# A change to a kernel

A Trainium2 kernel in raw Bass. Each change is traced through the code before it is run; then its result is given, and at the end why.

## The inputs

From the reference program:

~~~python
D_MODEL = 1024
BATCH = 1
SEQ = 512
DEPTH = 2
DEC_BATCH = 8
DEC_SEQ = 16
PAST_LEN = 256
CHUNK = 64
N_EVEN = (DEPTH + 1) // 2
N_ODD = DEPTH // 2
RMS_EPS = 1e-6
LN_EPS = 1e-5
CONF_DIM = 512
CONF_WIDTH = 31
SSD_HEADS = 8
SSD_HEAD_DIM = 64
SSD_DIM = SSD_HEADS * SSD_HEAD_DIM
SSD_STATE = 128
SSD_GROUPS = 2
SSD_CONV = 4
SSD_XBC = SSD_DIM + 2 * SSD_GROUPS * SSD_STATE
SSD_CHUNK = CHUNK
EV_PROJ = 2 * CONF_DIM + SSD_DIM + SSD_XBC + SSD_HEADS
EV_MIX = CONF_DIM + SSD_DIM
SC_DIM = 512
SC_WIDTH = 3
FOX_HEADS = 8
FOX_HEAD_DIM = 64
FOX_DIM = FOX_HEADS * FOX_HEAD_DIM
Q_BLOCK = 128
OD_PROJ = 3 * SC_DIM + 3 * FOX_DIM + FOX_HEADS
OD_MIX = SC_DIM + FOX_DIM
MEM_TOKENS = 256
MEM_HEADS = 4
MEM_HEAD_DIM = 128
MEM_DIM = MEM_HEADS * MEM_HEAD_DIM
FFN_DIM = -(-8 * D_MODEL // (3 * 256)) * 256
kernel_name = 'hybrid_stream_encoder_step'
~~~

The reference program's inputs, by name, type and shape:

~~~text
x_prompt: float32 [1, 512, 1024]
x_sample: float32 [8, 16, 1024]
state_conf_conv: float32 [1, 8, 30, 512]
state_ssd_conv: float32 [1, 8, 3, 1024]
state_ssd: float32 [1, 8, 8, 64, 128]
state_sconv: float32 [1, 8, 2, 512]
cache_fox_k: float32 [1, 8, 256, 8, 64]
cache_fox_v: float32 [1, 8, 256, 8, 64]
cache_fox_logf: float32 [1, 8, 256, 8]
cache_mem_k: float32 [2, 8, 256, 4, 128]
cache_mem_v: float32 [2, 8, 256, 4, 128]
mem_prompt: float32 [1, 256, 1024]
norm_mix_g: float32 [2, 1024]
norm_cross_g: float32 [2, 1024]
norm_mem_g: float32 [2, 1024]
norm_ffn_g: float32 [2, 1024]
ev_w_in: float32 [1, 1024, 2568]
ev_w_out: float32 [1, 1024, 1024]
conf_dw_w: float32 [1, 31, 512]
conf_dw_b: float32 [1, 512]
conf_ln_g: float32 [1, 512]
conf_ln_b: float32 [1, 512]
ssd_conv_w: float32 [1, 4, 1024]
ssd_conv_b: float32 [1, 1024]
ssd_dt_bias: float32 [1, 8]
ssd_a_log: float32 [1, 8]
ssd_d: float32 [1, 8]
ssd_norm_g: float32 [1, 512]
od_w_in: float32 [1, 1024, 3080]
od_w_out: float32 [1, 1024, 1024]
sconv_w: float32 [1, 3, 512]
fox_q_norm_g: float32 [1, 64]
fox_k_norm_g: float32 [1, 64]
fox_f_bias: float32 [1, 8]
xa_wq: float32 [2, 1024, 512]
xa_wk: float32 [2, 1024, 512]
xa_wv: float32 [2, 1024, 512]
xa_wo: float32 [2, 512, 1024]
xa_q_norm_g: float32 [2, 128]
xa_k_norm_g: float32 [2, 128]
ffn_w1: float32 [2, 1024, 2816]
ffn_w3: float32 [2, 1024, 2816]
ffn_w2: float32 [2, 2816, 1024]
~~~

## The kernel

This version passes the check below. Parts that the changes do not touch are left out, as marked.

~~~python
from contextlib import ExitStack
import numpy as np
import concourse.bass as bass
from concourse import mybir
F32 = mybir.dt.float32
F32R = mybir.dt.float32r
BF16 = mybir.dt.bfloat16
ALU = mybir.AluOpType
ACT = mybir.ActivationFunctionType
AX_X = mybir.AxisListType.X
P = 128
D = 1024
KD = D // P
SEQ, REQ, STEP = 512, 8, 16
NS = REQ * STEP
T = SEQ + NS
# ... lines 17 to 19 left out
HALF = KH // 2
# ... lines 21 to 26 left out
MH, MT = 4, 256
# ... lines 28 to 37 left out
RING = 4
WCH = 2048
LAYERS = 2
# ... lines 41 to 44 left out
for _n, _w in (("ident", P), ("ones", P), ("half", P), ("identb", P // 2), ("cmaskb", P // 2), ("lmaskb", P // 2),
               ("smaskb", P // 2), ("selb", 2 * P), ("hotb", NH), ("d8", NH), ("nd16", P), ("odd", 2),
               ("r16", P), ("m16", STEP)):
    _place(CONST, _n, _w)
EARLY = 2 * P
PAR = {}
for _n, _w in (("wdt", KD * NH), ("wf", KD * NH), ("mix0", KD), ("mix1", KD), ("cross0", KD), ("cross1", KD), ("mem0", KD), ("mem1", KD),
               ("ffn0", KD), ("ffn1", KD), ("cw", 4 * CW), ("cb", 4), ("lng", 4), ("lnb", 4),
               ("xw", KD * XW), ("xb", KD), ("gn", 4), ("sw", 4 * SW), ("fq", 1), ("fk", 1),
               ("xq0", 1), ("xq1", 1), ("xk0", 1), ("xk1", 1), ("dskip", 4),
               ("dtb", 1), ("alog", 1), ("fb", 1)):
    _place(PAR, _n, _w)
TILE = {}
for _n, _c in (("mk0", 4), ("mv0", 2), ("glu", 8), ("dtp", 1), ("mk1", 4), ("dt", 1), ("mv1", 2), ("xbc", 8),
               ("za", 2), ("tok", 1), ("zb", 2), ("evout", 8),
               ("q0", 4), ("xo0", 10), ("xt0", 2), ("wo0", 8), ("up0a", KH), ("down0a", 8), ("up0b", KH), ("down0b", 8),
               ("cgu", 8), ("fva", NCH - 1), ("fp", 1), ("fvb", 1), ("f", 1), ("gb", 4), ("fqk", 8),
               ("odout", 8),
               ("q1", 4), ("xo1", 10), ("xt1", 2), ("wo1", 8), ("up1a", KH), ("down1a", 8), ("up1b", KH), ("down1b", 8)):
# ... lines 64 to 70 stand in the diff
               + [(f"q1.{j}", 1) for j in range(4)] + [("ffn1", 8)]):
    _a, _m = _a + _c, _m + (_c == 0)
    APPLIED[_n] = _a
    if not _n.startswith("cross"):
        NORM.append((_c == 0, _m if _c == 0 else _a))
# ... lines 76 to 82 stand in the diff
        if _n == "var":
            USED.append(("conv", 3 + max(1, _k)))
        elif _n not in ADDS:
            USED.append(("summed", _s + _k + 1))
        elif _k > ADDS[_n]:
            USED.append(("summed", _s + 2))
        else:
            USED.append(("added", ADDED0[_n] + max(1, _k)))
    _s += {"mean": 1, "var": 1, "gn": 2, "evout": 0, "odout": 0, "wo0": 1, "wo1": 1, "down0b": 1}.get(_n, 2 if _n in ADDS else _c)
CHUNKS, CHUNK, PIECE0 = [], {}, {"_": 0}
def _chunks(name, count, width, ends):
    CHUNK[name] = len(CHUNKS)
    CHUNKS.extend(("w_" + name, i, width, ends(i)) for i in range(count))
def _pairs(tile):
    return lambda i: TILE0[tile] + 2 * i + 2
def _cross_ffn(l):
# ... lines 99 to 102 left out
    for half in "ab":
        for name in ("up" + l + half, "down" + l + half):
            PIECE0[name] = PIECE0["_"]
            count, width = (HALF, WCH) if name[0] == "u" else (KD, HALF * P)
# ... lines 107 to 118 left out
for _n, _c in (("cgu", 4), ("gb", 2), ("fqk", 4)):
# ... lines 120 to 123 left out
    _chunks(_n, _c, WCH, lambda i, p=PIECE0[_n]: -(p + 2 * i + 2))
# ... lines 125 to 144 left out
NX = 10
# ... lines 146 to 149 left out
def build(nc, dram):
    ctx = ExitStack()
    with ctx:
        def sb(name, shape):
            return ctx.enter_context(nc.sbuf_tensor(name, shape, F32))
        def sem(name):
            return ctx.enter_context(nc.semaphore(name))
        const = sb("const", [P, CONST["_"]])
        par = sb("par", [P, PAR["_"]])
# ... lines 159 to 163 left out
        def pr(name, i=0, rows=P):
            o = PAR[name][0] + i
            return par[0:rows, o:o + 1]
        x = sb("resid", [P, KD, T])
        with nc.sbuf_tensor("ring_split", [P, RING, WCH], F32R) as ring_r:
            pass
        ring = sb("ring", [P, RING, WCH])
        work = sb("work", [P, 4, T])
        sq = work[:, 0:2, :]
        with nc.sbuf_tensor("rstd_split", [P, 2, T], F32R) as rstd_r:
            pass
# ... lines 175 to 180 stand in the diff
        hot = ctx.enter_context(nc.sbuf_tensor("hot", [P, 2 * NH + 1 + P], F32R))
        csb = ctx.enter_context(nc.sbuf_tensor("cs_parts", [P, T], BF16))
        stats = sb("stats", [P, 2, 8])
        csend = sb("csend", [NH, NSEG])
        cdiag = sb("cdiag", [NH, NSEG, NH])
        decay = sb("decay", [P, NSEG, NH])
        toks = sb("toks", [P, 2, NCH, NH])
# ... lines 188 to 201 left out
        def overlay(name, at, *shape):
            with ExitStack() as over:
                if at:
                    over.enter_context(nc.sbuf_tensor(name + "_room", [P, at], F32))
                return over.enter_context(nc.sbuf_tensor(name, [P, *shape], F32R))
# ... lines 207 to 244 left out
        memx = arena[:, scan_room:scan_room + KD * MT].rearrange("p (k m) -> p k m", k=KD)
        acc = r(4, T)
        xbcc = r(KD, T)
        xbcc_at = r.at - KD * T
        memh = arena[:, xbcc_at:xbcc_at + LAYERS * KD * MT].rearrange("p (l k m) -> p l k m", l=LAYERS, k=KD)
        hT = r(512)
# ... lines 251 to 256 stand in the diff
        Lm = r(NH, P)
        Pm = [r(NH, P)]
        ysc = r(4, P)
        yrun = r(4 * P)
        brun = r(2, 256)
# ... lines 262 to 347 left out
        fP = [a.rearrange("p a b -> p (a b)").rearrange("p (e m) -> p e m", e=2) for a in (mkT[:, 0], mv[:, 0])]
# ... lines 349 to 353 left out
        G = [ctx.enter_context(nc.psum_tensor(f"G{i}", [P, 1024], F32)) for i in range(2)]
        S = ctx.enter_context(nc.psum_tensor("S", [P, 2, 512], F32))
        Q = ctx.enter_context(nc.psum_tensor("Q", [P, 2, 512], F32))
        QF = Q[:, :, :].rearrange("p a b -> p (a b)")
        HT = T // 2
        GF = [G[i][:, 512 - HT:512 + HT] for i in range(2)]
        fox_S = [S, G[0][:, :].rearrange("p (e m) -> p e m", e=2)]
        scan_X, scan_Y, scan_O, scan_S = G[0][:, 0:512], G[0][:, 512:1024], G[1][:, 0:512], G[1][:, 512:1024]
        scan_CB, scan_B, scan_E = Q[:, 0, 0:256], scan_X[:, 0:256], Q[:, 1, :]
        SF = S[:, :, :].rearrange("p a b -> p (a b)")[:, 512 - HT:512 + HT]
        def odout_out(i):
            return SF if i == 1 else GF[i % 2]
        assert TILE0["odout"] % 2 == 0
        fox_V = [G[1][:, 0:512], G[1][:, 512:1024]]
        high, split = sem("high"), sem("split")
        od_rows_hi, od_rows, od_high, od_split = map(sem, ("od_rows_hi", "od_rows", "od_high", "od_split"))
# ... lines 370 to 375 stand in the diff
        ones_in, const_in, par_in, mem_in, pads_in = map(
            sem, ("ones_in", "const_in", "par_in", "mem_in", "pads_in"))
        x_in = [sem(f"x_in{i}") for i in range(KD // 2)]
        chunk_in = [sem(f"chunk_in{i}") for i in range(RING)]
        tile_done = sem("tile_done")
        read = [sem(f"read{i}") for i in range(2)]
        S_done, Q_done = sem("S_done"), sem("Q_done")
        S_read = [sem(f"S_read{i}") for i in range(2)]
        Q_read = [sem(f"Q_read{i}") for i in range(2)]
        act_self, dve_self = sem("act_self"), sem("dve_self")
        sq_ready, sq_used = sem("sq_ready"), sem("sq_used")
        added = sem("added")
        stat_read, rstd_ready = sem("stat_read"), sem("rstd_ready")
        applied = sem("applied")
        mk_applied, pool_self = sem("mk_applied"), sem("pool_self")
        small_ready, outs = sem("small_ready"), sem("outs")
        conv, xconv, xbc_done = sem("conv"), sem("xconv"), sem("xbc_done")
        mixed, conv_added, h_free, early_outs = map(sem, ("mixed", "conv_added", "h_free", "early_outs"))
        dt_abs, dt_log, cs_ready, de_ready = map(sem, ("dt_abs", "dt_log", "cs_ready", "de_ready"))
        state_in, gated, gn_squared, gn_added = map(sem, ("state_in", "gated", "gn_squared", "gn_added"))
        scan_x, scan_b, scan_l, scan_e, scan_y, scan_s, scan_run = map(
            sem, ("scan_x", "scan_b", "scan_l", "scan_e", "scan_y", "scan_s", "scan_run"))
        btok_ready, lm_ready, ee_ready, run_off = map(sem, ("btok_ready", "lm_ready", "ee_ready", "run_off"))
        xdt_ready, xdte_ready, pm_ready, y_read, state_ready = map(
            sem, ("xdt_ready", "xdte_ready", "pm_ready", "y_read", "state_ready"))
        skip_ready, crun_ready, run_decayed, run_state, run_added = map(
            sem, ("skip_ready", "crun_ready", "run_decayed", "run_state", "run_added"))
        forget_ready, run_zero, run_ready = map(
            sem, ("forget_ready", "run_zero", "run_ready"))
        fox_done, fox_neg, fox_exp, fox_norm = map(sem, ("fox_done", "fox_neg", "fox_exp", "fox_norm"))
        turn_done, turn_read, value_done, value_read = map(
            sem, ("turn_done", "turn_read", "value_done", "value_read"))
        neg_ready, prob_ready, qblk_ready = map(sem, ("neg_ready", "prob_ready", "qblk_ready"))
        keys_in = [sem(f"keys_in{i}") for i in range(2)]
        values_in = [sem(f"values_in{i}") for i in range(2)]
        xcache_in = [sem(f"xcache_in{i}") for i in range(4)]
        sc_out = sem("sc_out")
        sc_in, flog_in, f_abs, f_log, f_ready, gbc = map(
            sem, ("sc_in", "flog_in", "f_abs", "f_log", "f_ready", "gbc"))
# ... lines 415 to 418 left out
        def tile_wait(eng, n):
            eng.wait_ge(tile_done, n + 1)
        def read_wait(eng, n):
            eng.wait_ge(read[n % 2], n // 2 + 1)
# ... lines 423 to 426 left out
        def piece(name, u, s):
# ... lines 428 to 431 left out
            KT = src.shape[1]
# ... lines 433 to 443 left out
        def _(sp):
# ... lines 445 to 447 left out
            def load(c, idx, free):
                array, _, width, _ = CHUNKS[c]
                if free is not None:
                    done, count = free
# ... lines 452 to 454 left out
            def slot_free(c):
                if c < RING:
                    return None
                count = CHUNKS[c - RING][3]
# ... lines 459 to 472 left out
            while c < len(CHUNKS):
                name, idx = CHUNKS[c][0][2:], CHUNKS[c][1]
                if name.startswith(("up", "down")):
                    count = HALF if name[0] == "u" else KD
# ... lines 477 to 483 left out
                    for u in range(loops * RING, count):
                        load(c + u, slice(u, u + 1), slot_free(c + u))
                    c += count
                else:
                    if c == CHUNK["fqk"]:
                        short_conv_states()
                    load(c, slice(idx, idx + 1), slot_free(c))
                    c += 1
        @block.gpsimd
        def _(pool):
# ... lines 494 to 501 left out
                pool.dma_start(aglu[:, j, CPROMPT:].rearrange("p (r t) -> p r t", r=REQ)[:, :, 0:CW - 1],
                               dram["conf_state"][:, j]).then_inc(pads_in, 16)
            for j in range(KD):
                pool.dma_start(xbcp[:, j, XPROMPT:].rearrange("p (r t) -> p r t", r=REQ)[:, :, 0:XW - 1],
                               dram["xbc_state"][:, j]).then_inc(pads_in, 16)
# ... lines 507 to 514 stand in the diff
            memory_keys(0)
            pool.wait_ge(pads_in, 16 * 12)
            for j in range(4):
                read_wait(pool, TILE0["glu"] + 2 * j + 1)
                store(dram["o_conf_p"][:, j], aglu[:, j, SEQ:SEQ + CW - 1], early=True)
                store(dram["o_conf_s"][:, j], aglu[:, j, CPROMPT:].rearrange(
                    "p (r t) -> p r t", r=REQ)[:, :, STEP:], early=True)
            memory_keys(1)
            for j in range(KD):
# ... lines 524 to 528 left out
                read_wait(pool, xbc_tile(j))
# ... lines 530 to 533 left out
            pool.wait_ge(mk_applied, LAYERS * MH)
            store(dram["o_mk"], mkT[:, :, :, :])
            read_wait(pool, TILE0["mv1"])
            read_wait(pool, TILE0["mv1"] + 1)
# ... lines 538 to 548 left out
            def cross_caches(l, pairs, after, values_after=None):
                tile_wait(pool, after)
# ... lines 551 to 604 left out
            tile_wait(pool, TILE0["fqk"] + 7)
            fox_keys(0)
            fox_values(0)
            for c in range(NCH):
                read_wait(pool, fv_tile(c))
# ... lines 610 to 613 left out
            pool.wait_ge(applied, APPLIED["fqk.7"])
# ... lines 615 to 626 left out
            for j in range(KD):
                read_wait(pool, TILE0["down1b"] + j)
# ... lines 629 to 632 left out
        def _(pe):
            nsq, nready, nstat = [0], [0], [0]
            nS, nQ = [0, 0], [0, 0]
            def mm(out, lhsT, rhs, start, stop, **kw):
                return nc.tensor.matmul(out, lhsT, rhs, start=start, stop=stop, **kw)
            def chunk(c):
                pe.wait_ge(chunk_in[c % RING], 16 * (c // RING + 1))
                return c % RING
# ... lines 641 to 652 stand in the diff
                    if width > 512:
                        m = mm(out[:, 512:width], w, rhs(k)[:, 512:width], first, last)
                    if halfway is not None and k == KT // 2 - 1:
                        m.then_inc(halfway, 1)
                m.then_inc(tile_done, 1)
            def split_product(n, slot, p, KT, rhs, weights="up", before=None, normed=None, start=0, stop=True):
# ... lines 659 to 662 left out
                for k in range(KT):
                    if normed is not None:
                        pe.wait_ge(applied, normed + k)
                    for wpart, xpart in ((0, 0), (0, 1), (1, 0)):
                        w = split_weights(weights, slot, wpart)[:, k * P:(k + 1) * P]
                        for f in range(2):
                            fr = slice(f * HT, (f + 1) * HT)
                            m = mm(out[:, fr], w, (rhs[xpart][k] if start is None else rhs[:, xpart, start + k, :])[:, fr],
                                   k == 0 and not start and wpart + xpart == 0,
                                   stop and k == KT - 1 and wpart == 1)
# ... lines 673 to 675 left out
            def stat(k, tiles, ones, width=T, src=None):
                if k == 0:
                    pe.wait_ge(stat_read, nstat[0])
                    for b in range(2):
                        pe.wait_ge(Q_read[b], nQ[b])
                    nstat[0] += 1
                if src is None:
                    pe.wait_ge(sq_ready, nready[0] + 1)
                    src = sq[:, nready[0] % 2, :]
                    nready[0] += 1
                wide = min(512, width)
                m = mm(QF[:, 0:wide], ones, src[:, 0:wide], k == 0, k == tiles - 1)
                if width > 512:
                    m = mm(QF[:, 512:width], ones, src[:, 512:width], k == 0, k == tiles - 1)
                m.then_inc(sq_used, 1)
# ... lines 691 to 697 left out
            ones, ident = cst("ones"), cst("ident")
            def projections(name, tiles, KT, rhs, cols=256, after=None, norm=None):
                normed = APPLIED[norm] - KD + 1 if norm else None
                for n in range(tiles):
                    if n % 2 == 0:
                        s = chunk(CHUNK[name] + n // 2)
                    project(TILE0[name] + n, s, n % 2 * P, KT, rhs, cols=cols, normed=None if n else normed)
                    if after:
                        after(n)
            def residual_stat(name, width=T):
                pe.wait_ge(added, ADDED0[name] + KD - 2)
                nready[0] += KD - 1
                stat(0, 2, ones, width, src=rstd[:, nstat[0] % 2, :])
                stat(1, 2, ones, width)
            def narrow(n, wname, rows_of):
                out = begin(n)
                pe.wait_ge(par_in if wname == "wdt" else wf_ready, 16 if wname == "wdt" else 1)
                for k in range(KD):
                    q, o = k % 4, PAR[wname][0] + k * NH
                    rows, w = slice(32 * q, 32 * q + 32), par[:, o:o + 32]
                    mm(out[rows, 0:512], w, rows_of[:, k, 0:512], k < 4, k >= 4, tile_position=(0, 32 * q))
                    m = mm(out[rows, 512:T], w, rows_of[:, k, 512:T], k < 4, k >= 4, tile_position=(0, 32 * q))
                m.then_inc(tile_done, 1)
            def narrow_sum(n, n_parts, parts):
                out = begin(n)
                read_wait(pe, n_parts)
# ... lines 724 to 755 stand in the diff
            memory_keys(0)
            memory_values(0)
            projections("glu", 8, KD, rows(h), norm="mix0")
            narrow(TILE0["dtp"], "wdt", h)
            memory_keys(1)
            narrow_sum(TILE0["dt"], TILE0["dtp"], dt_parts)
            memory_values(1)
            projections("xbc", 8, KD, rows(h), after=lambda n: n == 5 and conv_stat(3))
            s = chunk(CHUNK["z"])
            for n in range(2):
                project(z_tile(n), s, n % 2 * P, KD, rows(h))
            nready[0] += 4
# ... lines 768 to 783 left out
            def scan_ahead(c):
                fr = slice(c * P, (c + 1) * P)
# ... lines 786 to 793 left out
                for gr in range(2):
                    pe.wait_ge(lm_ready, 2 * c - 1 + gr if c else 0)
                    o = S[:, gr, :].rearrange("p (h l) -> p h l", h=4)
                    mm(o, cstb("identb"), mask.unsqueeze(1).broadcast_to([P, 4, P]), True, False,
                       skip_group_check=True)
                    mm(o, csb[0:CSK, fr], hotb[:, NH + 4 * gr:NH + 4 * gr + 4].unsqueeze(2).broadcast_to([CSK, 4, P]),
                       False, False, skip_group_check=True)
# ... lines 801 to 813 left out
            def scan_outputs(c):
                fr, b = slice(c * P, (c + 1) * P), c % 2
# ... lines 816 to 823 left out
                for j in range(4):
                    mm(scan_Y[:, j * P:(j + 1) * P], skip[:, j, :], xbcc[:, j, fr], j == 0, False,
                       skip_group_check=True)
# ... lines 827 to 907 left out
            for i in range(2, 8):
# ... lines 909 to 912 left out
                for k in range(KD):
                    if i == 2:
                        pe.wait_ge(ev_rows, k + 1)
                    for part, (w, rhs) in enumerate(((w_hi, ev_hi), (w_hi, ev_lo), (w_lo, ev_hi))):
                        for f in range(2):
                            fr = slice(f * HT, (f + 1) * HT)
# ... lines 919 to 922 left out
            def cross_and_ffn(l):
# ... lines 924 to 928 left out
                for n in range(4):
                    split_product(TILE0[f"q{l}"] + n, n % 2, PIECE0[f"q{l}"] + n, KD, hq[l], f"q{l}", start=None,
                                  normed=None if n else APPLIED[f"cross{l}"] - KD + 1)
# ... lines 932 to 1003 left out
                def output_half(n, f):
# ... lines 1005 to 1007 left out
                    fr = slice(f * HT, (f + 1) * HT)
# ... lines 1009 to 1023 left out
                for half in "ab":
                    t0, p0 = TILE0[f"up{l}{half}"], PIECE0[f"up{l}{half}"]
                    first = APPLIED[f"ffn{l}"] - KD + 1 if half == "a" else None
# ... lines 1027 to 1046 left out
            def token_sums():
                total = rstd[:, nstat[0] % 2, :]
# ... lines 1049 to 1051 left out
                for c in range(NCH):
                    m = mm(Q[:, 1, 256 + c:257 + c], total[:, c * P:(c + 1) * P], ones[:, 0:1], True, True,
                           skip_group_check=True)
                m.then_inc(rtok_done, 1)
            def frame_major_split(n, c):
                out = begin(n)
                pe.wait_ge(fv_split, 4)
                for k in range(KD):
                    for xpart in range(2):
                        mm(out[:, 0:512], hs[:, xpart, k, c * P:(c + 1) * P], fv_hi[:, k, :], k + xpart == 0, False,
                           skip_group_check=True)
# ... lines 1063 to 1091 left out
            def fox_scores(it):
# ... lines 1093 to 1096 left out
                if kind == "prompt":
                    fr = slice(qt * P, (qt + 1) * P)
                    pe.wait_ge(applied, APPLIED[f"fqk.{2 * j + 1}"])
                    for a in range(0, w, 256):
                        z = min(a + 256, w)
                        for e in range(2):
                            half = slice(64 * e, 64 * e + 64)
                            mm(slot[:, e, a:z], fqk[half, j, fr], fqk[half, 4 + j, a:z], a == 0, False,
                               skip_group_check=True)
                    pe.wait_ge(forget_ready, 1)
                    for e in range(2):
                        fs, hh = slice(64 * e, 64 * e + 32 + NH), NH + 2 * j + e
                        mm(slot[:, e, 0:w], hot[fs, hh:hh + 1].broadcast_to([32 + NH, P]), forget[fs, 0:w],
                           False, False, skip_group_check=True)
                    for e in range(2):
                        fs, hh = slice(64 * e, 64 * e + 32 + NH), 2 * j + e
                        mm(slot[:, e, 0:w], forget[fs, fr], hot[fs, hh:hh + 1].broadcast_to([32 + NH, w]),
                           False, False, skip_group_check=True)
                    for e in range(2):
                        m = mm(slot[:, e, qt * P:w], cstb("identb"), cstb("cmaskb"), False, True,
                               skip_group_check=True)
                else:
# ... lines 1119 to 1130 left out
                    for i in range(2):
                        rq = 2 * p + i
                        mm(slot[:, i, 0:w], hot[fs, 2 * NH + 1:2 * NH + 1 + P], run_forget[fs, rq % 4, :], False, False,
                           skip_group_check=True)
                        mm(slot[:, i, 0:w], run_query[fs, rq % 4, :], hot[fs, 2 * NH:2 * NH + 1].broadcast_to([32 + NH, w]),
                           False, False, skip_group_check=True)
                        m = mm(slot[:, i, PAST:w], cst("r16", STEP), cst("m16", STEP), False, True,
                               skip_group_check=True)
# ... lines 1139 to 1182 left out
            def odout_tile(i, ks):
# ... lines 1184 to 1188 left out
                for k in ks:
                    for part, (w, rhs) in enumerate(((w_hi, od_hi), (w_hi, od_lo), (w_lo, od_hi))):
                        for f in range(2):
                            fr = slice(f * HT, (f + 1) * HT)
# ... lines 1193 to 1220 left out
        def _(act):
            nsq, nsum, nstat, nself = [0], [0], [0], [0]
            def A(*a, **k):
                return nc.scalar.activation(*a, **k)
            def own(ins):
                ins.then_inc(act_self, 1)
                nself[0] += 1
                act.wait_ge(act_self, nself[0])
            def square(src, width=T):
                if nsq[0] >= 2:
                    how, count = USED[nsq[0] - 2]
                    act.wait_ge({"summed": sq_used, "added": added, "conv": conv_added}[how], count)
                A(sq[:, nsq[0] % 2, 0:width], src, ACT.Square).then_inc(sq_ready, 1)
                nsq[0] += 1
            def sums(tiles):
                nsum[0] += tiles
                act.wait_ge(sq_used, nsum[0])
                m = nstat[0]
                if m >= 2:
                    by_pool, count = NORM[m - 2]
                    act.wait_ge(mk_applied if by_pool else applied, count)
                nstat[0] += 1
                return rstd[:, m % 2, :]
            def inv_std(tiles, scale, eps=0, width=T):
                r = sums(tiles)[:, 0:width]
                A(r, QF[:, 0:width], ACT.Ln, scale=scale, bias=small[:, eps:eps + 1]).then_inc(stat_read, 1)
                act.wait_ge(stat_read, nstat[0])
                A(r, r, ACT.Exp, scale=-0.5).then_inc(rstd_ready, 1)
            def log_exp_table():
                nc.scalar.preload_act_table_set("natural_log_exp_and_others")
            def residual_inv_std(tiles):
                inv_std(tiles, 1.0 / D)
            def evacuate(dst, n, func=ACT.Copy, width=T, out=G):
                tile_wait(act, n)
                A(dst, out[n % 2][:, 0:width], func).then_inc(read[n % 2], 1)
            def head_norms(dst, n0, tiles, scale, width=T, out=G, after=None, first=None, eps=0, last=None):
                for j in range(tiles):
                    evacuate(dst(j), n0 + j, width=width, out=out)
                    if after:
                        after(j)
                    read_wait(act, n0 + j)
                    square(dst(j), width)
                    if first and j == 0:
                        first()
                    if j:
                        inv_std(1, scale, eps, width)
                if last:
                    last()
                inv_std(1, scale, eps, width)
            def high_row(out, j, gain):
                A(out[0][j] if isinstance(out, list) else out[:, 0, j, :], x[:, j, :], ACT.Copy, scale=pr(gain, j)).then_inc(h_hi, 1)
            def high_part(name, u, s, done, count, i=0):
# ... lines 1273 to 1275 left out
                act.wait_ge(done, count)
                src, hi, _ = piece(name, u, s)
                A(hi, src, ACT.Copy).then_inc(high, 1)
            def residual_squares(name, each=None):
                for j in range(KD):
                    read_wait(act, TILE0[name] + j)
                    if each:
                        each(j)
                    square(x[:, j, :])
            log_exp_table()
            act.wait_ge(small_ready, 1)
# ... lines 1287 to 1302 stand in the diff
                    read_wait(act, t0 + 2 * (j - 2) + 1)
                evacuate(tmp[:, j % 2, :], t0 + 2 * j, ACT.Sigmoid)
            act.wait_ge(par_in, 16)
            evacuate(dt_parts, TILE0["dtp"])
            log_exp_table()
            memory(1)
            def xbc_rows(j):
                n = xbc_tile(j)
                tile_wait(act, n)
                a, b = padded(xbcp, j, XW - 1, XPROMPT, XREQ, XW - 1)
                A(a, G[n % 2][:, 0:SEQ], ACT.Copy)
                A(b, runs(G[n % 2][:, SEQ:T]), ACT.Copy).then_inc(read[n % 2], 1)
# ... lines 1315 to 1317 left out
            def z_gate(j):
                evacuate(zs[:, j, :], z_tile(j), ACT.Silu)
            act.wait_ge(dt_abs, 1)
            own(A(dtb[:, 2, :], dtb[:, 2, :], ACT.Exp, scale=-1.0))
            A(small[0:NH, 3:4], pr("alog", 0, NH), ACT.Exp)
            A(dtb[:, 2, :], dtb[:, 2, :], ACT.Ln, bias=small[0:NH, 2:3]).then_inc(dt_log, 1)
            act.wait_ge(applied, APPLIED["mem"])
# ... lines 1325 to 1329 left out
            A(r, QF[:, 0:T], ACT.Copy).then_inc(stat_read, 1)
            act.wait_ge(stat_read, nstat[0])
            A(r, r, ACT.Copy, scale=1.0 / CONF).then_inc(rstd_ready, 1)
            xbc_silu(2)
            xbc_rows(6)
            act.wait_ge(applied, APPLIED["mean"])
# ... lines 1336 to 1366 left out
            def chunk_squares(c):
                fr = slice(c * P, (c + 1) * P)
# ... lines 1369 to 1404 left out
                    tile_wait(act, TILE0["evout"] + i - 2)
# ... lines 1406 to 1415 left out
            def cross_and_ffn(l):
                act.wait_ge(outs, 16 * (ODD_OUTS if l else SCAN_OUTS))
                first = NX * l
                def exps(it):
# ... lines 1420 to 1423 left out
                    for sl in range(2):
                        m = A(xP[:, it % 3, sl, :], S[:, b, sl * MT:(sl + 1) * MT], ACT.Exp, scale=SCALE_X,
                              bias=stats[:, b, 2 + sl:3 + sl], accum_out=stats[:, b, 4 + sl:5 + sl])
# ... lines 1427 to 1446 left out
                head_norms(lambda j: xq[l][:, j, :], t0, 4, 1.0 / P, eps=5, out=GF,
                           after=beside_head,
                           last=lambda: exps(0))
# ... lines 1450 to 1589 left out
            for j in range(KD):
                if j < 6:
                    odout_high(j + 2)
                read_wait(act, TILE0["odout"] + j)
# ... lines 1594 to 1597 left out
        def _(dve):
            v = nc.vector
            nself, nnorm, nadd = [0], [0], [0]
            def own(ins):
                ins.then_inc(dve_self, 1)
                nself[0] += 1
                dve.wait_ge(dve_self, nself[0])
            def norm(pairs, gain, width=T):
                m = nnorm[0]
                dve.wait_ge(rstd_ready, m + 1)
                for j, (dst, src) in enumerate(pairs):
                    v.scalar_tensor_tensor(out=dst, in0=src, scalar=gain(j), in1=rstd[:, m % 2, 0:width],
                                           op0=ALU.mult, op1=ALU.mult).then_inc(applied, 1)
                nnorm[0] += 1
            def norm_x(name):
                norm([(h[:, k, :], x[:, k, :]) for k in range(KD)], lambda k: pr(name, k))
            def add_residual(name, after=None, total=None, out=G, special={}):
                for j in range(KD):
                    n = TILE0[name] + j
                    tile_wait(dve, n)
                    src = special.get(j, out[n % 2][:, 0:T])
                    v.tensor_tensor(x[:, j, :], x[:, j, :], src, ALU.add)\
                        .then_inc(read[n % 2], 1)
                    add_square(name, j, total=total)
                    if after:
                        after(j)
                add_square(name, KD, total=total)
            def add_square(name, j, width=T, total=None):
                if j < 2:
                    return
                m = nnorm[0]
                total = rstd[:, m % 2, 0:width] if total is None else total
# ... lines 1630 to 1636 stand in the diff
                    v.tensor_tensor(total, total, sq[:, (j - 1) % 2, 0:width], ALU.add).then_inc(added, 1)
                nadd[0] += 1
            def low_row(out, j, gain, rows):
                dve.wait_ge(h_hi, rows + j + 1)
                hi, lo = (out[part][j] if isinstance(out, list) else out[:, part, j, :] for part in range(2))
                v.scalar_tensor_tensor(out=lo, in0=x[:, j, :], scalar=pr(gain, j),
                                       in1=hi.bitcast(F32), op0=ALU.mult, op1=ALU.subtract)\
                    .then_inc(applied, 1)
# ... lines 1645 to 1647 left out
                v.tensor_tensor(lo, src, hi.bitcast(F32), ALU.subtract).then_inc(split, 1)
            v.memset(small[:, 0:1], 1e-6)
            v.memset(small[:, 1:2], 1e-5)
            v.memset(small[:, 5:6], 1e-12)
            v.memset(small[:, 2:3], 1.0).then_inc(small_ready, 1)
            v.memset(aglu[:, :, 0:CW - 1], 0.0)
# ... lines 1654 to 1680 stand in the diff
                v.tensor_scalar(dtb[:, 1, :], G[n % 2][0:NH, 0:T], pr("dtb", 0, NH), None, ALU.add)\
                    .then_inc(read[n % 2], 1)
                read_wait(dve, n)
                v.scalar_tensor_tensor(out=dtb[:, 2, :], in0=dtb[:, 1, :], scalar=-1.0, in1=dtb[:, 1, :],
                                       op0=ALU.mult, op1=ALU.max).then_inc(dt_abs, 1)
            def subtract_mean():
                m = nnorm[0]
                dve.wait_ge(rstd_ready, m + 1)
                for k in range(4):
                    v.tensor_tensor(acc[:, k, :], acc[:, k, :], rstd[:, m % 2, :], ALU.subtract)\
                        .then_inc(applied, 1)
                nnorm[0] += 1
            taps_done = [0]
            def conv_taps(count):
                for at in range(taps_done[0], taps_done[0] + count):
# ... lines 1696 to 1698 left out
                    tap = pr("cw", j * CW + w)
                    if w == 0:
                        ins = v.tensor_scalar(out, src, tap, pr("cb", j), ALU.mult, ALU.add)
                    else:
                        dve.wait_ge(conv, at - 1)
                        ins = v.scalar_tensor_tensor(out=out, in0=src, scalar=tap, in1=out,
# ... lines 1705 to 1709 left out
            for j in range(4):
                n = TILE0["glu"] + 2 * j
                read_wait(dve, n)
                tile_wait(dve, n + 1)
                a, b = padded(aglu, j, CW - 1, CPROMPT, CREQ, CW - 1)
                v.tensor_tensor(a, tmp[:, j % 2, 0:SEQ], G[(n + 1) % 2][:, 0:SEQ], ALU.mult)
                v.tensor_tensor(b, runs(tmp[:, j % 2, SEQ:T]), runs(G[(n + 1) % 2][:, SEQ:T]), ALU.mult)\
                    .then_inc(read[(n + 1) % 2], 1)
                read_wait(dve, n + 1)
# ... lines 1719 to 1721 left out
            def conv_sum(first, ready, part):
                m = nnorm[0]
                total = rstd[:, m % 2, :]
# ... lines 1725 to 1732 left out
            def decay_sums():
# ... lines 1734 to 1737 left out
                v.tensor_copy(hot[:, 2 * NH:2 * NH + 1], cst("ones")[:, 0:1])
# ... lines 1739 to 1756 left out
                for at, w, s0, ns in ((0, P, 0, 4), (SEQ, STEP, 4, REQ)):
                    seg = lambda row: dtb[:, row, at:at + w * ns].rearrange("p (s t) -> p s t", s=ns)
                    ins = v.tensor_tensor(seg(2), seg(3), csend[:, s0:s0 + ns].unsqueeze(2).broadcast_to([NH, ns, w]),
# ... lines 1760 to 1762 left out
            for j in range(KD):
# ... lines 1764 to 1772 left out
                for w in range(XW):
                    for i in range(2):
# ... lines 1775 to 1777 left out
                        else:
                            dve.wait_ge(xconv, done - 1)
                            ins = v.scalar_tensor_tensor(out=out[i], in0=src, scalar=pr("xw", j * XW + w),
# ... lines 1781 to 1794 left out
            def scan_inputs(c):
# ... lines 1796 to 1803 left out
                for gr in range(2):
                    dve.wait_ge(lm_ready, 2 * c + gr + 1)
                    ins = v.tensor_tensor(Pm[b][:, 4 * gr:4 * gr + 4, :], Lm[:, 4 * gr:4 * gr + 4, :],
# ... lines 1807 to 1809 left out
            def scan_results(c):
                fr, b = slice(c * P, (c + 1) * P), c % 2
# ... lines 1812 to 1858 left out
            def cross_and_ffn(l):
                dve.wait_ge(outs, 16 * (ODD_OUTS if l else SCAN_OUTS))
                own(v.memset(xqb[l], 0.0))
                first = NX * l
# ... lines 1863 to 1875 left out
                def normalise(it):
                    b, i = it % 2, first + it
                    dve.wait_ge(S_read[b], i // 2 + 1)
                    total = v.reciprocal(stats[:, b, 6:8], stats[:, b, 4:6])
# ... lines 1880 to 1886 left out
                def results(it):
# ... lines 1888 to 1890 left out
                    if it < 8:
# ... lines 1892 to 1895 left out
                        ins = v.tensor_tensor(lo, o, hi.bitcast(F32), ALU.subtract)
                    else:
                        b = it % 2
                        dve.wait_ge(prob_ready, first + it + 1)
                        ins = v.tensor_tensor(xov[l][:, b, :, :], o[:, 0:512].rearrange("p (s d) -> p s d", s=2),
                                              stats[:, b, 6:8].unsqueeze(2).broadcast_to([P, 2, MT]), ALU.mult)
                    ins.then_inc(read[n % 2], 1)
                def run_results(it):
                    n = TILE0[f"xt{l}"] + it - 8
                    tile_wait(dve, n)
                    for part in range(2):
                        for sl in range(2):
                            at = SEQ + (2 * (it - 8) + sl) * 2 * STEP
                            for odd in range(2):
# ... lines 1910 to 1916 left out
                                else:
                                    ins = v.tensor_tensor(lo, src, hi.bitcast(F32), ALU.subtract)
# ... lines 1919 to 1966 left out
                def gated_tile(j, n, silus, step=0):
                    at = bass.ds(step * (RING * T) + j * T, T)
                    raw, hi, lo = tmp[:, j % 2, :], gf[:, 0, at], gf[:, 1, at]
                    own = step * (3 * RING) + (nself[0] + 3 * j)
# ... lines 1971 to 2040 left out
            def forget_sums():
# ... lines 2042 to 2057 left out
                for at in (32, 96):
                    ins = v.tensor_tensor(forget[at:at + NH, :], fcp, forget[0:NH, :].bitcast(F32), ALU.subtract)
                ins.then_inc(forget_ready, 1)
            taps = [0]
            def short_conv(j):
                dve.wait_ge(sc_in, 16 * 4)
                read_wait(dve, TILE0["cgu"] + 2 * j + 1)
                for w in range(SW):
                    for i in range(2):
# ... lines 2067 to 2070 left out
                        else:
                            dve.wait_ge(gbc, taps[0] - 1)
                            ins = v.scalar_tensor_tensor(out=out, in0=src, scalar=pr("sw", j * SW + w), in1=out,
# ... lines 2074 to 2095 left out
            for j in range(4):
                ins = v.tensor_tensor(cacc[:, j, :], cacc[:, j, :], odd_std, ALU.mult)
# ... lines 2098 to 2170 left out
            def fox_results(it):
# ... lines 2172 to 2175 left out
                if kind == "prompt":
                    fr = slice(qt * P, (qt + 1) * P)
                    own(v.tensor_copy(fox_hi[:, j, fr], out[:, 0:P]))
                    ins = v.tensor_tensor(fox_lo[j // 2][:, j % 2, fr], out[:, 0:P], fox_hi[:, j, fr].bitcast(F32),
                                          ALU.subtract)
                else:
                    dve.wait_ge(fox_norm, it + 1)
                    ins = v.tensor_tensor(fov[:, j % 2, :, :], out[:, 0:2 * P].rearrange("p (i d) -> p i d", i=2),
                                          finv[:, j, :].unsqueeze(2).broadcast_to([P, 2, P]), ALU.mult)
                ins.then_inc(value_read, 1)
            def fox_run_results(it):
# ... lines 2187 to 2197 left out
                for e in range(2):
                    half = slice(64 * e, 64 * e + 64)
                    for a in range(2):
                        ins = v.tensor_tensor(new_rows(fox_lo[a][half]), srcs[e][:, 2 * a:2 * a + 2],
# ... lines 2202 to 2239 left out
def _weights(w, width=256):
# ... lines 2241 to 2377 left out
~~~

## The check

Each version is built for the chip and then run in the instruction-level simulator with its race detector on. The run must end, and the outputs must be finite and agree with the reference within bounds. A version can fail by a data race, a semaphore race, a deadlock, NaN or inf, wrong values, a read of memory that it has not written, or a refusal by the build. The simulator fills memory that was never written with NaN and refuses most reads of bytes that still belong to an earlier tile. The race detector takes semaphore waits and drains, with what follows from them, as order. Queue order serves between TensorE's matmuls and transposes, except in the row-tile case below; on another engine it does not order a compute instruction's write after an earlier compute instruction's read, whatever the distance. It also counts as data races, when nothing orders them, two engines on one PSUM bank and 32-partition quadrant, reads included; two matmuls from different row tiles of one tiling mode into one bank and quadrant; and two Pool instructions in which different Q7 cores both read or both write the same 16 partitions, the cores being counted from each operand's start partition. A wait on an engine's compute instruction covers its earlier compute instructions. Most reads of SBUF or PSUM bytes last written under another tensor's name are refused, padding included.

## Change 1, to the kernel above

~~~diff
--- before.py
+++ after.py
@@ -64,7 +64,7 @@
     _place(TILE, _n, _c)
 TILE0 = {k: v[0] for k, v in TILE.items() if k != "_"}
 APPLIED, NORM, _a, _m = {}, [], 0, 0
-for _n, _c in ([("mem", 16), ("mix0", 8)] + [(f"mk{l}.{j}", 0) for l in range(2) for j in range(4)]
+for _n, _c in ([("mem", 8)] + [(f"mk0.{j}", 0) for j in range(4)] + [("mix0", 8)] + [(f"mk1.{j}", 0) for j in range(4)]
                + [("mean", 4), ("var", 4), ("gn0", 2), ("gn1", 2), ("cross0", 8)]
                + [(f"q0.{j}", 1) for j in range(4)] + [("ffn0", 8), ("mix1", 8)]
                + [(f"fqk.{j}", 1) for j in range(8)] + [("cross1", 8)]
@@ -76,7 +76,7 @@
 ADDS = {"mem": 6, "x": 6, "evout": 7, "wo0": 7, "down0b": 7, "odout": 7, "wo1": 7}
 ADDED0 = dict(zip(ADDS, np.cumsum([0] + list(ADDS.values())).tolist()))
 SQUARE0, USED, _s = {}, [], 0
-for _n, _c in (("mem", 8), ("x", 8), ("mk", 8), ("mean", 0), ("var", 4), ("gn", 0), ("evout", 8), ("q0", 4), ("wo0", 8),
+for _n, _c in (("mem", 8), ("mk0", 4), ("x", 8), ("mk1", 4), ("mean", 0), ("var", 4), ("gn", 0), ("evout", 8), ("q0", 4), ("wo0", 8),
                ("down0b", 8), ("fqk", 8), ("odout", 8), ("q1", 4), ("wo1", 8)):
     SQUARE0[_n] = len(USED)
     for _k in range(_c):
@@ -175,6 +175,7 @@
         rstd = sb("rstd", [P, 2, T])
         tmp = work[:, 2:4, :]
         mkT = sb("mkT", [P, LAYERS, MH, MT])
+        mem_rtok = sb("mem_rtok", [P, 2])
         mv = sb("mv", [P, LAYERS, 2, 512])
         small = sb("small", [P, 8])
         rtok = sb("rtok", [P, 8])
@@ -251,6 +252,7 @@
         xdt, xdte, btok = [r(512)], [r(512)], [r(256)]
         dt_rows = r(4, T)
         dtb = dt_rows[0:NH]
+        mem_eps = r(MT)
         dt_parts = dt_rows[:, 3, :]
         r = Region()
         h0T = r(REQ, 512)
@@ -370,6 +372,7 @@
         half_used = sem("half_used")
         ev_rows_hi, ev_used, ev_rows, ev_high, ev_split = map(
             sem, ("ev_rows_hi", "ev_used", "ev_rows", "ev_high", "ev_split"))
+        mem_scaled, mem_tok, mem_key_eps = map(sem, ("mem_scaled", "mem_tok", "mem_key_eps"))
         wo_high, wo_split = sem("wo_high"), sem("wo_split")
         rtok_done, fv_high_done, fv_split, wf_ready = map(sem, ("rtok_done", "fv_high_done", "fv_split", "wf_ready"))
         h_hi, q_eps, silu = map(sem, ("h_hi", "q_eps", "silu"))
@@ -507,8 +510,8 @@
             def memory_keys(l):
                 for i in range(l * MH, (l + 1) * MH):
                     key = mkT[:, l, i % MH, :]
-                    pool.wait_ge(rstd_ready, i + 3)
-                    nc.gpsimd.tensor_tensor(key, key, rstd[:, i % 2, 0:MT], ALU.mult).then_inc(pool_self, 1)
+                    pool.wait_ge(rstd_ready, i + (3 if l else 2))
+                    nc.gpsimd.tensor_tensor(key, key, rstd[:, (i + (0 if l else 1)) % 2, 0:MT], ALU.mult).then_inc(pool_self, 1)
                     pool.wait_ge(pool_self, i + 1)
                     nc.gpsimd.tensor_scalar(key, key, pr(f"xk{l}"), 1.0, ALU.mult, ALU.mult)\
                         .then_inc(mk_applied, 1)
@@ -641,12 +644,14 @@
             def begin(n, before=None):
                 pe.wait_ge(read[n % 2], n // 2 if before is None else before)
                 return G[n % 2]
-            def project(n, wslot, col, KT, rhs, cols=256, width=T, normed=None, halfway=None):
+            def project(n, wslot, col, KT, rhs, cols=256, width=T, normed=None, halfway=None, scaled=None):
                 out = begin(n)
                 wide = min(512, width)
                 for k in range(KT):
                     if normed is not None:
                         pe.wait_ge(applied, normed + k)
+                    if scaled is not None:
+                        pe.wait_ge(scaled, k + 1)
                     w = ring[:, wslot, k * cols + col:k * cols + col + P]
                     first, last = k == 0, k == KT - 1
                     m = mm(out[:, 0:wide], w, rhs(k)[:, 0:wide], first, last)
@@ -724,32 +729,51 @@
                 pe.wait_ge(const_in, 16)
                 mm(out[0:NH, 0:512], cst("d8"), parts[:, 0:512], True, True)
                 mm(out[0:NH, 512:T], cst("d8"), parts[:, 512:T], True, True).then_inc(tile_done, 1)
-            def frame_major(n, lhs, sa, sc, normed=None):
+            def frame_major(n, lhs, sa, sc, beside):
                 out = begin(n)
                 for k in range(KD):
-                    if normed is not None:
-                        pe.wait_ge(applied, normed + k)
+                    if k in beside:
+                        beside[k]()
                     mm(out[:, 0:256], lhs(k), ring[:, sa, k * 256:(k + 1) * 256], k == 0, k == KD - 1,
                        skip_group_check=True)
                     m = mm(out[:, 256:512], lhs(k), ring[:, sc, k * 256:(k + 1) * 256], False, k == KD - 1,
                            skip_group_check=True)
                 m.then_inc(tile_done, 1)
-            residual_stat("mem", MT)
+            def key_stat(l, j):
+                if l == 0:
+                    pe.wait_ge(mem_key_eps, j + 1)
+                stat(0, 1, ones, MT)
             def memory_keys(l):
                 for n in range(4):
                     if n % 2 == 0:
                         s = chunk(CHUNK[f"mk{l}"] + n // 2)
                     project(TILE0[f"mk{l}"] + n, s, n % 2 * P, KD, lambda k: memh[:, l, k, :], width=MT,
-                            normed=APPLIED["mem"] - (2 - l) * KD + 1 if n == 0 else None)
+                            normed=1 if l and n == 0 else None, scaled=mem_scaled if l == 0 and n == 0 else None)
                     if l == 0 and n == 1:
-                        residual_stat("x")
-                    if n:
-                        stat(0, 1, ones, MT)
-                stat(0, 1, ones, MT)
+                        total = rstd[:, nstat[0] % 2, :]
+                        last = sq[:, 1, :]
+                        pe.wait_ge(added, ADDED0["mem"] + KD - 2)
+                        nready[0] += KD - 1
+                        stat(0, 2, ones, MT, src=total)
+                        pe.wait_ge(sq_ready, KD)
+                        for m2 in range(2):
+                            fr = slice(m2 * P, (m2 + 1) * P)
+                            mm(Q[:, 1, 256 + m2:257 + m2], total[:, fr], ones[:, 0:1], True, False,
+                               skip_group_check=True)
+                            m = mm(Q[:, 1, 256 + m2:257 + m2], last[:, fr], ones[:, 0:1], False, True,
+                                   skip_group_check=True)
+                        m.then_inc(mem_tok, 1)
+                        stat(1, 2, ones, MT)
+                    if n >= 2 - l:
+                        key_stat(l, n - 2 + l)
+                if l:
+                    key_stat(l, 3)
             def memory_values(l):
                 sa, sc = chunk(CHUNK[f"mv{l}"]), chunk(CHUNK[f"mv{l}"] + 1)
+                beside = [{}, {}] if l else [{2: lambda: key_stat(0, 2), 5: lambda: key_stat(0, 3)},
+                                             {5: lambda: residual_stat("x")}]
                 for m2 in range(2):
-                    frame_major(TILE0[f"mv{l}"] + m2, lambda k: memh[:, l, k, m2 * P:(m2 + 1) * P], sa, sc)
+                    frame_major(TILE0[f"mv{l}"] + m2, lambda k: memh[:, l, k, m2 * P:(m2 + 1) * P], sa, sc, beside[m2])
             def conv_stat(adds):
                 pe.wait_ge(conv_added, adds)
                 stat(0, 1, ones, src=rstd[:, nstat[0] % 2, :])
@@ -1287,16 +1311,43 @@
             act.wait_ge(mem_in, 16)
             for k in range(KD):
                 square(memx[:, k, :], MT)
-            inv_std(2, 1.0 / D, width=MT)
+            def memory_scales():
+                r = sums(2)[:, 0:MT]
+                act.wait_ge(mem_tok, 1)
+                own(A(mem_rtok[:, :], Q[:, 1, 256:258], ACT.Ln, scale=1.0 / D, bias=small[:, 0:1]))
+                A(mem_rtok[:, :], mem_rtok[:, :], ACT.Exp, scale=-0.5)
+                A(r, QF[:, 0:MT], ACT.Ln, scale=1.0 / D, bias=small[:, 0:1]).then_inc(stat_read, 1)
+                act.wait_ge(stat_read, nstat[0])
+                own(A(mem_eps, r, ACT.Exp))
+                A(r, r, ACT.Exp, scale=-0.5).then_inc(rstd_ready, 1)
+            def memory_values(l, m2):
+                if l:
+                    evacuate(mv[:, l, m2, :], TILE0[f"mv{l}"] + m2, width=512)
+                    return
+                n = TILE0["mv0"] + m2
+                tile_wait(act, n)
+                A(mv[:, 0, m2, :], G[n % 2][:, 0:512], ACT.Copy, scale=mem_rtok[:, m2:m2 + 1]).then_inc(read[n % 2], 1)
+            def memory(l):
+                head_norms(lambda j: mkT[:, l, j, :], TILE0[f"mk{l}"], 4, 1.0 / P, MT)
+                for m2 in range(2):
+                    memory_values(l, m2)
+            for j in range(4):
+                n, key = TILE0["mk0"] + j, mkT[:, 0, j, :]
+                evacuate(key, n, width=MT)
+                if j == 1:
+                    memory_scales()
+                read_wait(act, n)
+                square(key, MT)
+                if j == 2:
+                    inv_std(1, 1.0 / P, 5, MT)
+            for j in range(1, 4):
+                inv_std(1, 1.0 / P, 5, MT)
             for k in range(KD):
                 act.wait_ge(x_in[k // 2], 16)
                 square(x[:, k, :])
-            def memory(l):
-                head_norms(lambda j: mkT[:, l, j, :], TILE0[f"mk{l}"], 4, 1.0 / P, MT,
-                           first=None if l else lambda: residual_inv_std(2))
-                for m2 in range(2):
-                    evacuate(mv[:, l, m2, :], TILE0[f"mv{l}"] + m2, width=512)
-            memory(0)
+            memory_values(0, 0)
+            residual_inv_std(2)
+            memory_values(0, 1)
             t0 = TILE0["glu"]
             for j in range(4):
                 if j >= 2:
@@ -1630,7 +1681,8 @@
                 dve.wait_ge(sq_ready, SQUARE0[name] + j)
                 if j == 2:
                     if m >= 2:
-                        dve.wait_ge(applied, NORM[m - 2][1])
+                        by_pool, count = NORM[m - 2]
+                        dve.wait_ge(mk_applied if by_pool else applied, count)
                     v.tensor_tensor(total, sq[:, 0, 0:width], sq[:, 1, 0:width], ALU.add).then_inc(added, 1)
                 else:
                     dve.wait_ge(added, nadd[0])
@@ -1654,27 +1706,35 @@
             v.memset(xbcp[:, :, 0:XW - 1], 0.0).then_inc(small_ready, 1)
             v.memset(csb[:, :], 0.0).then_inc(small_ready, 1)
             dve.wait_ge(par_in, 16)
+            dve.wait_ge(mem_in, 16)
+            for k in range(KD):
+                v.tensor_scalar(memh[:, 0, k, :], memx[:, k, :], pr("mem0", k), None, ALU.mult).then_inc(mem_scaled, 1)
             v.tensor_scalar(small[:, 4:5], pr("fq"), HD ** -0.5, None, ALU.mult)
             wf = par[:, PAR["wf"][0]:PAR["wf"][0] + KD * NH].rearrange("p (k n) -> p k n", k=KD)
             gains = par[:, PAR["mix1"][0]:PAR["mix1"][0] + KD]
             v.tensor_tensor(wf, wf, gains[:, :, None].broadcast_to([P, KD, NH]), ALU.mult).then_inc(wf_ready, 1)
-            dve.wait_ge(mem_in, 16)
             for j in range(KD):
                 add_square("mem", j, MT)
-            def memory_norm(l):
-                dve.wait_ge(rstd_ready, 1)
-                for k in range(KD):
-                    v.scalar_tensor_tensor(out=memh[:, l, k, :], in0=memx[:, k, :], scalar=pr(f"mem{l}", k),
-                                           in1=rstd[:, 0, 0:MT], op0=ALU.mult, op1=ALU.mult).then_inc(applied, 1)
-            memory_norm(0)
-            nnorm[0] += 1
+            def add_key_eps(j):
+                at = SQUARE0["mk0"] + j
+                dve.wait_ge(sq_ready, at + 1)
+                v.scalar_tensor_tensor(out=sq[:, at % 2, 0:MT], in0=mem_eps, scalar=1e-6, in1=sq[:, at % 2, 0:MT],
+                                       op0=ALU.mult, op1=ALU.add).then_inc(mem_key_eps, 1)
+            dve.wait_ge(rstd_ready, 1)
+            add_key_eps(0)
+            add_key_eps(1)
+            for k in range(KD):
+                v.scalar_tensor_tensor(out=memh[:, 1, k, :], in0=memx[:, k, :], scalar=pr("mem1", k),
+                                       in1=rstd[:, 0, 0:MT], op0=ALU.mult, op1=ALU.mult).then_inc(applied, 1)
+            add_key_eps(2)
+            add_key_eps(3)
+            nnorm[0] += 5
             for i in range(KD // 2):
                 dve.wait_ge(x_in[i], 16)
             for j in range(KD):
                 add_square("x", j)
-            memory_norm(1)
             norm_x("mix0")
-            nnorm[0] += 8
+            nnorm[0] += 4
             def step_sizes():
                 n = TILE0["dt"]
                 tile_wait(dve, n)
~~~

### Trace

1. Hunks in order.
- APPLIED/NORM: `mem` 16→8, `mk0.*` ahead of `mix0`.
- USED: `mk0` before `x`, `mk1` after.
- New SBUF `mem_rtok` [P,2]. New arena slice `mem_eps` of 256 words. New semaphores `mem_scaled`, `mem_tok`, `mem_key_eps`.
- Pool `memory_keys`: new `rstd_ready` values and slots.
- PE `project`: `scaled`. PE `frame_major`: `beside`. PE memory section: token sums into Q[:,1,256:258] and a moved order of stats.
- ACT: `memory_scales`, unrolled keys 0, scaled mv0.
- DVE `add_square`: Pool case. DVE prologue: `memh[:,0]` from raw memx, `add_key_eps`, `memh[:,1]` early, `nnorm` 5 and 4.

2. Tables. NORM becomes [0]=(F,8), [1..4]=(T,1..4), [5]=(F,16), [6..9]=(T,5..8). Do the stat numbers match? PE issues mem (0), mk0 (1 to 4), x (5), mk1 (6 to 9). ACT issues `memory_scales` (0), one `inv_std` at j=2 and three after (1 to 4), `residual_inv_std` (5), `memory(1)` (6 to 9). DVE nnorm is 5 at x, 6 after `norm_x`, then 10, which is mean. All three agree.

3. USED. mem squares 0..6 are "added" 1,1,2..6 and square 7 is summed 2. mk0 squares 8..11 are summed 3..6. x squares 12..18 are added 7,7,8..12 and square 19 is summed 8. mk1 squares 20..23 are summed 9..12. PE counts: two stats for mem, four keys, two for x, which gives sq_used 8; `nsum` is 2+4+2. PE nready runs 7→8, 12, 19→20, so x's last square is read at slot 1, where square 19 lies.

4. Token sums. `total` is rstd[:,0] (nstat 0), after `added` ≥ 6, and holds squares 0..6. `last` is sq[:,1], square 7, after `pe.wait_ge(sq_ready, KD)`. The pair per column is start True, then False. The second column's start clears the bits of bank 1 but not the data, as the Trainium skill's PSUM page says, and column 256 is already complete. Stat 0's open group lies in bank 0, cols 0:256, so it is not cleared. Could ACT's read of bank 1 meet a PE write? The `stat(1, 2, ones, MT)` behind the sums does not wait but writes only bank 0; PE's next statistic, key 0's, waits `stat_read` ≥ 1, and that increment is on a later ACT instruction than the read. The bank is quiet.

5. `memory_scales` on ACT. `own` separates Ln and Exp of `mem_rtok`. The in-place Exp is covered by the later Ln's `stat_read` and its wait, before mv0 uses it as scale. `r` is read into `mem_eps` under `own`, then overwritten. PE's reads of `total` precede sq_used 2, which `sums(2)` waits for. bias small[:,0:1] and small[:,5:6] are covered by `small_ready`.

6. Arithmetic. The raw key is k·s with s² = v = mean(x²)+1e-6. `mem_eps` = exp(ln v) = v. Each of 128 partitions gets 1e-6·v, and the scale 1/P gives mean(k'²)+1e-6·v, plus a tiny 1e-12. Its inverse root yields the normalised key with the original epsilon. mv0 row p of block m2 is token m2·128+p, and `mem_rtok[:, m2:m2+1]` holds that token's factor. Values stay right.

7. Key loop by hand. At j=0, square 8 goes to slot 0 after added 6. At j=1, evacuate, scales give rstd_ready 1, and square 9 waits sq_used 2. At j=2, square 10 needs sq_used 3: PE `key_stat(0,0)` after tile 2 needs mem_key_eps 1, and DVE needs rstd_ready 1 and sq_ready 9, all earlier. ACT then does stat 1, giving stat_read 2. At j=3, square 11 needs sq_used 4: `key_stat(0,1)` after tile 3 needs mem_key_eps 2 and stat_read 2. Both hold.

8. The rest of that loop. Stat 2 waits applied ≥ 8. DVE's eight memh[:,1] writes come after eps(0) and eps(1), and need nothing from ACT's stat 2. Stat 3 needs sq_used 5: PE in mv0, m2=0, k=2, where begin of tile 4 needs read[0] ≥ 2, given by tile 2. It also needs mk_applied 1. Stat 4 needs k=5's stat and mk_applied 2. No cycle appears.

9. Pool slots. Key i<4 waits rstd_ready i+2 and reads slot (i+1)%2. Key 0 is stat 1 in slot 1; key 3 is stat 4 in slot 0. Key 4 waits 7 and reads slot 0, which is stat 6. Are `par` bytes for xk0 ordered now that the first wait is only 2? rstd_ready 2 follows sq_used 3, mem_key_eps 1 and DVE's `par_in` wait. The chain holds. Each key's square also precedes its rstd_ready, so the in-place multiply cannot overtake it.

10. In-place `add_key_eps`. DVE earlier read sq slot 0 at add 6. Queue order would not order the write after that read, but ACT's square 8 waited added 6 and DVE waits sq_ready 9. Slot 1 closes the same way through sq_ready 10. Later ACT overwrites wait sq_used, after PE, after mem_key_eps.

11. x. DVE j=2 waits mk_applied 3 before writing rstd[:,1]. Stat 3 used that slot and Pool key 2 released it. PE's `residual_stat("x")` inside mv0's second tile needs added 12. ACT squares x before `memory_values(0,0)`, and nothing in that path needs tile 5. ACT then takes tile 4, stat 5, tile 5. The extra group sits in Q while the open one sits in G.

12. memh. `mem_scaled` is incremented eight times, and PE waits k+1 on tile 0. For l=1 PE waits applied 1+k. glu waits 16-8+1=9, the first mix0 row. ACT's later `APPLIED["mem"]` is 8, after every DVE read of memx, since the scaled copies precede. Memory 1's stats 6 to 9 wait Pool 4, applied 16, Pool 5 and Pool 6, each the slot's last reader.

13. Space and aliasing. `mem_eps` adds 1 KiB at the end of its region and `mem_rtok` 8 bytes. The Region class, `scan_room` and the arena total are left out, so overlap with memx or overflow cannot be formed here. Printed successive `r(...)` calls give distinct bytes. `dt_parts` still names dt_rows. Operands are legal: DVE and Pool additions are all in SBUF, ACT reads PSUM fp32, and the N=1 fp32 matmul has the same form as `token_sums`. Three more semaphores are a small growth.

14. Weighing. No fault was found in counts, slots, values or order. The riskiest new access is DVE's in-place write of sq while ACT and PE rotate it, closed by `pe.wait_ge(mem_key_eps, j + 1)` with the USED entries 3 to 6. The placement of `mem_eps` in unprinted space remains a small doubt. The forecast is a pass.

Verdict before the run: it passes the check (chance of passing: 81 in 100).

### Result

The version passed the check. It also gave the right result on a Trainium2 chip.

## Why change 1 passed

A near version deadlocked:

~~~text
DeadlockException: Deadlock detected!
simulate(): machine quiescent with 17 timeline(s) still parked — deadlock:
  core 0 I-393: parked on SemWait { wait: SyncWait { sync_type: semaphore, id: 152, ant_name: Some("rstd_ready"), wait_mode: sem_ge_imm, wait_value: Some(2), wait_reg: None }, receive_overhead_ns: 35 }
  core 0 I-6941: parked on SemWait { wait: SyncWait { sync_type: semaphore, id: 149, ant_name: Some("sq_used"), wait_mode: sem_ge_imm, wait_value: Some(4), wait_reg: None }, receive_overhead_ns: 8 }
[cut]
~~~

From that version to this one:

~~~diff
--- before.py
+++ after.py
@@ -765,9 +765,6 @@
                         m.then_inc(mem_tok, 1)
                         stat(1, 2, ones, MT)
-                    if l == 0 and n == 3:
-                        key_stat(0, 0)
-                        key_stat(0, 1)
-                    if l and n:
-                        key_stat(l, n - 1)
+                    if n >= 2 - l:
+                        key_stat(l, n - 2 + l)
                 if l:
                     key_stat(l, 3)
@@ -1342,5 +1339,5 @@
                 read_wait(act, n)
                 square(key, MT)
-                if j >= 3:
+                if j == 2:
                     inv_std(1, 1.0 / P, 5, MT)
             for j in range(1, 4):
~~~

The tightest point is the key loop on ACT for layer 0. `square` for key 3 is square 11, which waits on the USED entry of square 9, sq_used ≥ 4, so PE must have issued the stat of key 1. That stat first runs `pe.wait_ge(stat_read, nstat[0])` with nstat 2, met only once ACT has read key 0's sum from Q. The line `if j == 2:` puts that `inv_std` ahead of square 11. It waits sq_used 3, which PE gives with key 0's stat after tile 2, so the order closes.

In the near version the first key `inv_std` stood behind `if j >= 3:`, after `square(key, MT)`. ACT parked on `sq_used` ≥ 4 (I-6941), while PE, after key 0's stat, needed stat_read 2 from the instruction queued behind that square. Pool's key 0 then parks on `rstd_ready` ≥ 2 (I-393). The two printed waits are the message's; PE's wait on `stat_read` is cut off and is read from the code. Moving only PE's `key_stat` calls would likely not have helped, since key 1's stat keeps its `stat_read` wait (not run).

The rule comes from the code: one Q accumulator with `stat_read`, and two sq slots released by `sq_used`. The chip gave the right result too.

The trace in hindsight. The forecast was right. Step 7 decided it: square 11 needs sq_used 4, key 1's stat needs stat_read 2, and the `inv_std` at j=2 supplies it first. The tables of steps 2 and 3, recounted, agree: mk0 entries 3 to 6, x entries 7,7,8..12 then 8, mk1 entries 9 to 12. 

Step 14 ranked the in-place sq write as the riskiest access; the near run shows the order of `inv_std` against the squares was at least as tight, and step 7 had closed it. Step 13 left the placement of `mem_eps` open because the region lines are left out. The passing run settles that for these inputs.

To carry over. When statistics that share one PSUM accumulator and two square slots are reordered, check that each read of the accumulator is issued before the square whose slot wait needs the next statistic.
